# Four gated linear-attention mixers, layer norms and squared-ReLU feed-forward

A Trainium2 kernel in Tile, and a series of changes to it. Each change is traced through the code, then its result is given.

The kernel takes four prompt blocks of 512 tokens, with 32 decode tokens carried along, through input projections, four recurrent mixers, an output projection, layer norms and a feed-forward part. Each large product is three TensorE matmuls on F32R halves `hi` and `lo` of the operands, and `w_pump` loads and splits the weights ahead of them. Python generators emit the work: the main line issues the matmuls, short tasks empty PSUM, and the streams `ma` and `mb` run the mixers, the tasks and streams being stepped by `tick` against a modelled clock `R.clock`. Tiles come from tagged pools with fixed slot counts, and the framework derives the semaphores from the reads and writes. The clock decides when a generator is stepped, while the order of steps inside one generator is fixed by its code.

## The inputs

The reference program's inputs, by name, type and shape:

~~~text
x_prompt: float32 [1, 2048, 1024]
x_sample: float32 [8, 4, 1024]
state_a_conv: float32 [1, 8, 3, 768]
state_a_ssm: float32 [1, 8, 4, 64, 64]
state_b_conv: float32 [1, 8, 3, 512]
state_b_ssm: float32 [1, 8, 4, 64, 64]
state_c_ssm: float32 [1, 8, 4, 64, 64]
state_d_cmem: float32 [1, 8, 4, 64, 64]
state_d_nvec: float32 [1, 8, 4, 64]
state_d_mstab: float32 [1, 8, 4]
emb_ln_g: float32 [1024]
emb_ln_b: float32 [1024]
lb_logits_c: float32 [1, 256]
w_in: float32 [1, 1024, 3860]
conv_a_w: float32 [1, 4, 768]
conv_a_b: float32 [1, 768]
a_log_a: float32 [1, 4]
dt_bias_a: float32 [1, 4]
norm_a_g: float32 [1, 256]
conv_b_w: float32 [1, 4, 512]
conv_b_b: float32 [1, 512]
a_log_b: float32 [1, 4]
dt_bias_b: float32 [1, 4]
d_skip_b: float32 [1, 4]
norm_b_g: float32 [1, 256]
norm_c_g: float32 [1, 256]
i_bias_d: float32 [1, 4]
f_bias_d: float32 [1, 4]
norm_d_g: float32 [1, 256]
w_out: float32 [1, 1024, 1024]
ln1_g: float32 [1, 1024]
ln1_b: float32 [1, 1024]
w_up: float32 [1, 1024, 4096]
w_down: float32 [1, 4096, 1024]
ln2_g: float32 [1, 1024]
ln2_b: float32 [1, 1024]
~~~

## The kernel

This version passes the check below. Parts that the changes do not touch are left out, as marked.

~~~python
from collections import deque
from contextlib import ExitStack
import numpy as np
import concourse.bass as bass
import concourse.tile as tile
from concourse import mybir
from concourse._compat import with_exitstack
F32 = mybir.dt.float32
F32R = mybir.dt.float32r
I32 = mybir.dt.int32
U32 = mybir.dt.uint32
AF = mybir.ActivationFunctionType
ALU = mybir.AluOpType
AX = mybir.AxisListType
PSUM = bass.MemoryType.PSUM
DRAM = bass.MemoryType.DRAM
D = 1024
NB = 4
TB = 512
ND = 32
NTM = TB + ND
CPB = TB // 128
FFB = 8
EPS = 1e-6
ALPHA = 2.0 ** 0.25
NEG = -1e30
BIG = 1e30
FDEC = 1
NG = 45
EARLY_P = 6
EARLY_W = 1
SLACK = 0.0
SLACK_E = 0.3
PUNITS = ([("rows", "", 0, 0)] + [("copy", "C", i, i) for i in range(2)] + [("copy", "C", i, 6 + i) for i in range(2)]
# ... lines 35 to 38 left out
NPU = len(PUNITS)
PCOL = {}
def _pcols():
    n = 0
    for name, k in (("cAw", 24), ("cAb", 6), ("cBw", 16), ("cBb", 4), ("nA", 2), ("nB", 2), ("nC", 2), ("nD", 2),
                    ("dsk", 2), ("lbl", 2), ("eg", 8), ("eb", 8), ("l1g", 8), ("l1b", 8),
                    ("gbias", 1), ("alog", 1), ("ibias", 1)):
        PCOL[name] = n
        n += k
    return n
NPAR = _pcols()
CCOL = {}
def _ccols():
    n = 0
    for name, k in (("ident", 128), ("cmask", 128), ("nlm1", 128), ("lmt", 6 * 64), ("lmc", 6 * 64),
                    ("bones", 128), ("ones", 128), ("hsel", 2), ("sgn", 1), ("dmask", 32), ("rmask", 32),
                    ("mb", 128), ("mj", 8)):
        CCOL[name] = n
        n += k
    return n
NCON = _ccols()
# ... lines 60 to 62 left out
    def put(name, a, rows=128):
        c[:rows, CCOL[name]:CCOL[name] + a.shape[1]] = a
# ... lines 65 to 93 left out
    def __init__(self, gen):
        self.gen = gen
        self.ready = 0.0
        self.base = 0.0
        self.last = None
        self.end = 0.0
class _Run:
    def __init__(self):
        self.evac = []
        self.streams = {}
        self.clock = {"pe": 0.0, "act": 0.0, "dve": 0.0, "pool": 0.0, "dma": 0.0}
        self.main = _Task(None)
        self.cur = self.main
        self.moved = False
    def add(self, name, gen):
        self.streams.setdefault(name, deque()).append(_Task(gen))
    def start(self, gen):
        g = _Task(gen)
        if self._adv(g):
            self.evac.append(g)
# ... lines 114 to 128 left out
    def cost(self, eng, dur, lat):
        g, c = self.cur, self.clock
        t0 = c[eng]
        if g is not self.main:
            t0 = max(t0, g.base)
            if g.last is not None and g.last != eng:
                t0 = max(t0, g.end)
        c[eng] = t0 + dur
        if g is not self.main:
            g.last = eng
            g.end = max(t0 + dur + lat, g.end)
            g.ready = max(g.ready, g.end)
    def hold(self, us):
        g = self.cur
        g.ready = max(g.ready, self.clock["pe"]) + us
    def tick(self, fast=False):
        self.moved = False
        def ok(g, slack):
            return fast or g.ready <= self.clock["pe"] + slack
        self.evac = [g for g in list(self.evac) if not ok(g, SLACK_E) or self._adv(g)]
        for q in self.streams.values():
            if q and ok(q[0], SLACK) and not self._adv(q[0]):
                q.popleft()
    def until(self, cond):
        n = 0
        while not cond():
            self.tick()
            if not self.moved:
                t = [g.ready for g in self.evac] + [q[0].ready for q in self.streams.values() if q]
                self.clock["pe"] = max([self.clock["pe"] + 0.05] + ([min(t)] if t else []))
            n += 1
            assert n < 20000
class _Eng:
    def __init__(self, run, name, eng, cost):
        self.__dict__.update(_run=run, _name=name, _eng=eng, _cost=cost)
    def __getattr__(self, fn):
        f = getattr(self._eng, fn)
        def call(*a, **k):
            r = f(*a, **k)
            out = k["out"] if "out" in k else a[0]
            n = 1
            for x in out.shape[1:]:
                n *= x
            self._run.cost(self._name, self._cost(fn, n, out, k), 0.15)
            return r
        return call
def _pe_cost(fn, n, out, k):
    if fn == "transpose":
        return 0.107
    if k["lhsT"].dtype == F32R:
        return n * 0.000417
    return max(n, out.shape[0]) * 0.00084
def _dve_cost(fn, n, out, k):
    return 0.06 + n * (0.00625 if fn == "reciprocal" else 0.0021 if fn == "tensor_tensor_scan" else 0.00106)
def _act_cost(fn, n, out, k):
    return 0.09 + n * 0.0008
def _pool_cost(fn, n, out, k):
    return 0.08 + n * {"tensor_tensor": 0.0024, "tensor_scalar": 0.0013, "tensor_copy": 0.0036}.get(fn, 0.001)
def _stagger(gens, gap):
# ... lines 188 to 202 left out
def kernel_body(ctx: ExitStack, tc: tile.TileContext, t):
    nc = tc.nc
    R = _Run()
    cst = ctx.enter_context(tc.tile_pool(name="cst", bufs=1))
    sb1 = ctx.enter_context(tc.tile_pool(name="sb1", bufs=1))
    sb2 = ctx.enter_context(tc.tile_pool(name="sb2", bufs=2))
    sb3 = ctx.enter_context(tc.tile_pool(name="sb3", bufs=3))
    gp = ctx.enter_context(tc.tile_pool(name="gp", bufs=NG))
    sb4 = ctx.enter_context(tc.tile_pool(name="sb4", bufs=4))
    a2p = ctx.enter_context(tc.tile_pool(name="a2p", bufs=6))
    a1p = ctx.enter_context(tc.tile_pool(name="a1p", bufs=7))
    b2p = ctx.enter_context(tc.tile_pool(name="b2p", bufs=3))
    b1p = ctx.enter_context(tc.tile_pool(name="b1p", bufs=12))
    psd = ctx.enter_context(tc.tile_pool(name="psd", bufs=4, space=PSUM))
    psa = ctx.enter_context(tc.tile_pool(name="psa", bufs=2, space=PSUM))
    psb = ctx.enter_context(tc.tile_pool(name="psb", bufs=2, space=PSUM))
    drp = ctx.enter_context(tc.tile_pool(name="drp", bufs=1, space=DRAM))
    V = _Eng(R, "dve", nc.vector, _dve_cost)
    S = _Eng(R, "act", nc.scalar, _act_cost)
    G = _Eng(R, "pool", nc.gpsimd, _pool_cost)
    T = _Eng(R, "pe", nc.tensor, _pe_cost)
    mult, add, sub = ALU.mult, ALU.add, ALU.subtract
    vmax, vmin = ALU.max, ALU.min
    def dma(out, in_):
        nc.sync.dma_start(out=out, in_=in_)
        R.cost("dma", 0.55, 2.5)
    def A(out, in_, func, scale=1.0, bias=0.0):
        S.activation(out=out, in_=in_, func=func, scale=scale, bias=bias)
    def ln(out, in_, scale=1.0, bias=0.0):
        A(out, in_, AF.Ln, scale, bias)
    def ex(out, in_, scale=1.0, bias=0.0):
        A(out, in_, AF.Exp, scale, bias)
    def cp(out, in_, scale=1.0):
        A(out, in_, AF.Copy if scale == 1.0 else AF.Identity, scale)
    def tt(out, a, b, op, eng=None):
        (eng or V).tensor_tensor(out=out, in0=a, in1=b, op=op)
    def ts(out, a, s1, op0, s2=None, op1=None, eng=None):
        if op1 is None:
            (eng or V).tensor_scalar(out=out, in0=a, scalar1=s1, scalar2=None, op0=op0)
        else:
            (eng or V).tensor_scalar(out=out, in0=a, scalar1=s1, scalar2=s2, op0=op0, op1=op1)
    def stt(out, a, s, b, op0, op1):
        V.scalar_tensor_tensor(out=out, in0=a, scalar=s, in1=b, op0=op0, op1=op1)
    def tvp(n):
        now = max(R.clock["pe"], R.cur.ready)
        v = max(R.clock["dve"], now) + _dve_cost("tensor_tensor", n, None, None)
        g = max(R.clock["pool"], now) + _pool_cost("tensor_tensor", n, None, None)
        return G if g < v else V
    def cpv(out, in_, n):
        now = max(R.clock["pe"], R.cur.ready)
        if max(R.clock["act"], now) + _act_cost("", n, None, None) <= max(R.clock["dve"], now) + _dve_cost("", n, None, None):
            cp(out, in_)
        else:
            V.tensor_copy(out, in_)
    def bcf(ap, n):
        a = ap.unsqueeze(len(ap.shape))
        return a.to_broadcast(list(ap.shape) + [n])
    def bc1(ap, n):
        a = ap.unsqueeze(1)
        return a.to_broadcast([ap.shape[0], n] + list(ap.shape[1:]))
    def mm(out, lhsT, rhs, start=True, stop=True):
        T.matmul(out, lhsT=lhsT, rhs=rhs, start=start, stop=stop)
    def g2(dt=F32):
        return gp.tile([128, NTM], dt, tag="g", name="g")
    def _sub(pool, tag, width):
        def f(*shape):
            n = 1
            for x in shape:
                n *= x
            x = pool.tile([128, width], F32, tag=tag, name=tag)[:, 0:n]
            if len(shape) == 2:
                x = x.rearrange("p (a b) -> p a b", a=shape[0])
            elif len(shape) == 3:
                x = x.rearrange("p (a b c) -> p a b c", a=shape[0], b=shape[1])
            return x
        return f
    ta2 = _sub(a2p, "a2", 512)
    ta1 = _sub(a1p, "a1", 256)
    tb2 = _sub(b2p, "b2", 512)
    tb1 = _sub(b1p, "b1", 260)
    ctx.enter_context(tc.manual_schedule())
    nc.scalar.preload_act_table_set("natural_log_exp_and_others")
    con = cst.tile([128, NCON], F32, name="con")
    par = cst.tile([128, NPAR], F32, name="par")
    dma(con, t["consts"])
    dma(par, t["params"])
    lng = cst.tile([128, D], F32, name="lng")
    lnb = cst.tile([128, D], F32, name="lnb")
    def C(name, n, off=0, rows=128):
        return con[0:rows, CCOL[name] + off:CCOL[name] + off + n]
    def PR(name, i=0, rows=128):
        return par[0:rows, PCOL[name] + i:PCOL[name] + i + 1]
    ident = C("ident", 128)
    ones = C("ones", 128)
    bones = C("bones", 128)
    def tr(out, in_, k=128):
        T.transpose(out=out, in_=in_, identity=con[0:k, CCOL["ident"]:CCOL["ident"] + k])
    kzA = cst.tile([128, 4, 128], F32, name="kzA")
    kzD = cst.tile([128, 4, 128], F32, name="kzD")
    SA = cst.tile([128, 2, 2, 64], F32, name="SA")
    SB = cst.tile([128, 2, 2, 64], F32, name="SB")
    SC = cst.tile([128, 2, 2, 64], F32, name="SC")
    SD = cst.tile([128, 2, 2, 65], F32, name="SD")
    for z in (kzA, kzD, SA, SB, SC, SD):
        G.memset(z, 0.0)
    haloA = [cst.tile([128, 3], F32, name=f"haloA{i}") for i in range(6)]
    haloB = [cst.tile([128, 3], F32, name=f"haloB{i}") for i in range(4)]
    for z in haloA + haloB:
        G.memset(z, 0.0)
    epsT = cst.tile([128, 1], F32, name="epsT")
    G.memset(epsT, EPS)
    gb = cst.tile([16, 1], F32, name="gb")
    tt(gb, PR("gbias", 0, 16), C("sgn", 1, 0, 16), mult)
    negA = cst.tile([16, 1], F32, name="negA")
    ex(negA, PR("alog", 0, 16))
    ts(negA, negA, -1.0, mult)
    m0 = cst.tile([16, 8], F32, name="m0")
    dma(m0, t["m_init"])
    mprev = cst.tile([16, 1], F32, name="mprev")
    G.memset(mprev, 0.0)
    lbt = cst.tile([128, 2], F32, name="lbt")
    lb1 = cst.tile([128, 2], F32, name="lb1")
    lmx = cst.tile([128, 2], F32, name="lmx")
    lse = cst.tile([128, 2], F32, name="lse")
    lbl = par[:, PCOL["lbl"]:PCOL["lbl"] + 2]
    ts(lmx, lbl, NEG, vmax)
    tt(lse, lbl, lmx, sub)
    ex(lse, lse)
    lsum = cst.tile([128, 2], F32, name="lsum")
    ts(lsum, lse, 0.0, add)
    V.reciprocal(out=lsum, in_=lsum)
    tt(lse, lse, lsum, mult)
    tt(lbt, lse, lse, sub)
    ts(lb1, lbt, -1.0, mult, 1.0, add)
    hTd = [drp.tile([128, 8, TB], F32, name=f"hTd{b}") for b in range(NB)]
    yTd = [drp.tile([128, 8, TB], F32, name=f"yTd{b}") for b in range(NB)]
    hTx = drp.tile([128, 8, ND], F32, name="hTx")
    yTx = drp.tile([128, 8, ND], F32, name="yTx")
    UD_ = {}
    for b in range(NB):
        UD_[b] = {g: drp.tile([CPB, 128, k, 128], F32, name=f"U{g}{b}") for g, k in (("A", 8), ("B", 6), ("C", 10), ("D", 8))}
    UX = {g: drp.tile([128, k, ND], F32, name=f"X{g}") for g, k in (("A", 8), ("B", 6), ("C", 10), ("D", 8))}
    RB = [drp.tile([2, 16, TB], F32, name=f"RB{b}") for b in range(NB)]
    RBx = drp.tile([2, 16, ND], F32, name="RBx")
    units = []
    wst = {"nload": 0, "nsplit": 0, "cur": 0}
    raws, his = {}, {}
    def w_pump():
        cur = wst["cur"]
        while wst["nload"] < min(cur + 5, len(units)):
            i = wst["nload"]
            w = sb4.tile([128, 4, 128], F32, tag="wraw", name="wraw")
            dma(w, units[i])
            raws[i] = w
            wst["nload"] += 1
            if wst["nsplit"] < min(cur + 3, wst["nload"]):
                w_split()
        while wst["nsplit"] < min(cur + 3, len(units)):
            w_split()
    def w_split():
        i = wst["nsplit"]
        w = raws.pop(i)
        hi = sb4.tile([128, 4, 128], F32R, tag="whi", name="whi")
        lo = sb4.tile([128, 4, 128], F32R, tag="wlo", name="wlo")
        cpv(hi, w, 512)
        tt(lo, w, hi.bitcast(F32), sub, tvp(512))
        his[i] = (hi, lo)
        wst["nsplit"] += 1
    def pieces(nt):
        if nt <= 512:
            return [(psd.tile([128, 512], F32, tag="d", name="pd"), 0, nt)]
        h = nt // 2
        return [(psd.tile([128, 512], F32, tag="d", name="pd"), 0, h), (psd.tile([128, 512], F32, tag="d", name="pd"), h, nt - h)]
    def gemm(ps, xs):
        nk = len(xs)
        first = True
        for k0 in range(0, nk, 4):
            w_pump()
            hi, lo = his.pop(wst["cur"])
            wst["cur"] += 1
            for kk in range(4):
                xh, xl = xs[k0 + kk]
                last = k0 + kk == nk - 1
                seq = ((hi, xh), (lo, xh), (hi, xl))
                for n, (w, x) in enumerate(seq):
                    for p, c0, cn in ps:
# ... lines 389 to 391 left out
    def segs(ps, nt):
        out = []
        for p, c0, cn in ps:
            out.append((p[:, 0:cn], c0, c0 + cn))
        return out
    def rstd_small(dst, var, n, w, scale=1.0):
        l = sb2.tile([128, w], F32, tag="rsl", name="rsl")
        ln(l[:n], var, scale, epsT[:n])
        ex(dst, l[:n], -0.5)
    def ln_rs(mv, n, w):
        rs = sb4.tile([128, w], F32, tag=f"brs{w}", name="brs")
        v = sb4.tile([128, w], F32, tag=f"bv{w}", name="bv")
        y2 = sb4.tile([128, w], F32, tag=f"by2{w}", name="by2")
        nm = sb4.tile([128, w], F32, tag=f"bnm{w}", name="bnm")
# ... lines 406 to 413 left out
        return rs, nm
    done = {"h": set(), "P": set(), "mix": set(), "ln1": set(), "ln2": set()}
    hT = {}
    XS = {}
    pend = {}
    accs = {}
    def split_kt(st, k, nt):
        hi = g2(F32R)
        lo = g2(F32R)
        cpv(hi[:, 0:nt], st[:, 0:nt], nt)
        tt(lo[:, 0:nt], st[:, 0:nt], hi[:, 0:nt].bitcast(F32), sub, tvp(nt))
        return hi, lo
    def split_next(key):
        if not pend[key]:
            return
        k, st, nt = pend[key].popleft()
        XS[key].append(split_kt(st, k, nt))
    def queue_set(key, tiles, nt):
        pend[key] = deque((k, x, nt) for k, x in enumerate(tiles))
        XS[key] = []
    def fin_set(key):
        R.until(lambda: key in pend)
        while pend[key]:
            split_next(key)
        return XS.pop(key)
    def affine_t(out, p, k, g, b_, i):
        if i % 2:
            A(out, p, AF.Identity, PR(g, k), PR(b_, k))
        else:
            ts(out, p, PR(g, k), mult, PR(b_, k), add)
    def ln0_start():
# ... lines 445 to 452 left out
        for (src, n), x in zip(tiles, xs):
            st = sb2.tile([128, 2, 6], F32, tag="bst", name="bst")
            for half in range(2):
                V.bn_stats(out=st[:n, half, :], in_=x[half][:n, 0:512])
            mv = sb2.tile([128, 1, 2], F32, tag="bmv", name="bmv")
# ... lines 458 to 461 left out
        px = psa.tile([128, 512], F32, tag="a", name="pa_")
        hT[0] = []
        for k in range(8):
            half, j = k // 4, k % 4
            p = psd.tile([128, 512], F32, tag="d", name="pd")
# ... lines 467 to 472 left out
            hT[0].append(h)
            hi, lo = g2(F32R), g2(F32R)
            if k % 2:
                V.tensor_copy(hi, h)
            else:
                cp(hi, h)
            tt(lo, h, hi.bitcast(F32), sub)
            XS.setdefault(("P", 0), []).append((hi, lo))
            dma(hTd[0][:, k, :], h[:, 0:TB])
            dma(hTx[:, k, :], h[:, TB:NTM])
    def ln0(b):
        hT[b] = [g2() for _ in range(8)]
        def one(i):
# ... lines 486 to 491 left out
            st = sb2.tile([128, 2, 6], F32, tag="bst", name="bst")
            for half in range(2):
                V.bn_stats(out=st[:, half, :], in_=x[half][:, 0:512])
            mv = sb2.tile([128, 1, 2], F32, tag="bmv", name="bmv")
# ... lines 496 to 503 left out
            for half in range(2):
                p = psd.tile([128, 512], F32, tag="d", name="pd")
# ... lines 506 to 531 left out
    def load_kt(src, srcx, k, nt):
        st = g2()
        dma(st[:, 0:TB], src[:, k, :])
        if nt > TB:
            dma(st[:, TB:nt], srcx[:, k, :])
        return st
    TSB = {}
    def sgm(z, nt):
        a = g2()
        V.tensor_scalar(out=a[:, 0:nt].bitcast(I32), in0=z[:, 0:nt].bitcast(I32), scalar1=0x7fffffff, scalar2=None, op0=ALU.bitwise_and)
        yield None
        ex(a[:, 0:nt], a[:, 0:nt], -1.0)
        ln(a[:, 0:nt], a[:, 0:nt], 1.0, 1.0)
        yield None
        stt(a[:, 0:nt], z[:, 0:nt], 0.0, a[:, 0:nt], vmin, sub)
        yield None
        ex(a[:, 0:nt], a[:, 0:nt])
        yield a
    def store_u(b, g, slot, z, nt):
        dma(UD_[b][g][:, :, slot, :].rearrange("c p t -> p c t"), z[:, 0:TB].rearrange("p (c t) -> p c t", c=CPB))
        if nt > TB:
            dma(UX[g][:, slot, :], z[:, TB:nt])
    def evac_copy(ps, nt, scale=1.0):
        z = g2()
        for p, a, e in segs(ps, nt):
            cp(z[:, a:e], p, scale)
        return z
    def u_copy(b, ps, nt, g, slot, scale=1.0):
        z = evac_copy(ps, nt, scale)
        R.hold(1.0)
        yield
        store_u(b, g, slot, z, nt)
# ... lines 564 to 577 left out
    def u_conv(b, ps, nt, g, j):
# ... lines 579 to 584 left out
        if nt > TB:
            rx = sb2.tile([128, 8, 7], F32, tag="prx", name="prx")
# ... lines 587 to 650 left out
    RW = cst.tile([128, NTM], F32, name="RW")
    G.memset(RW, 0.0)
    def u_rows(b, ps, nt):
# ... lines 654 to 701 left out
        nM, rsr, al, wl = s2, pl, z, it
        tt(nM[w], g_[w], m_[w], sub)
        tt(al[w], it[w], g_[w], sub)
        for c in range(CPB):
            sl = slice(c * 128, c * 128 + 128)
# ... lines 707 to 709 left out
        if nt > TB:
            tt(v8(rsr), v8(nM), bcf(m0, 4), add)
            tt(v8(wl), v8(al), bcf(v8(nM)[:, :, 3], 4), add)
        yield
        V.tensor_copy(mprev, m_[:, TB - 1:TB])
        cp(rw[32:48, 0:nt], al[w])
        cp(rw[64:80, 0:nt], m_[w])
        cp(rw[96:112, 0:nt], wl[w])
        yield
        yield
# ... lines 720 to 728 left out
        pp = psd.tile([128, 512], F32, tag="d", name="pd")
# ... lines 730 to 732 left out
        if nt > TB:
            px = psd.tile([128, 512], F32, tag="d", name="pd")
            tr(px[0:ND, 0:128], rw[:, TB:nt])
        todo = [("p", pp, 128, CPB)] + ([("x", px, ND, 1)] if nt > TB else [])
        for nm, q, n, cc in todo:
            qv = q[:n, 0:cc * 128].rearrange("p (c k) -> p c k", c=cc)
            tsb = cst.tile([128, cc, 16], F32, name=f"tsb{b}{nm}")
            be = cst.tile([128, cc, 4], F32, name=f"be{b}{nm}")
            eg = cst.tile([128, cc, 4], F32, name=f"eg{b}{nm}")
            we = cst.tile([128, cc, 12], F32, name=f"we{b}{nm}")
            em = cst.tile([128, cc, 4], F32, name=f"em{b}{nm}")
            cp(tsb[:n, :, 0:4], qv[:, :, 4:8])
            cp(tsb[:n, :, 4:16], qv[:, :, 32:44])
            ex(be[:n], qv[:, :, 12:16], -1.0)
            ex(eg[:n], tsb[:n, :, 4:8], -1.0)
# ... lines 748 to 750 left out
    def u_gen(b, u, ps, nt):
        kind, g, i, slot = PUNITS[u]
        if kind == "rows":
            return u_rows(b, ps, nt)
        if kind == "cf":
            return u_cf(b, ps, nt, i)
        if kind == "conv":
            return u_conv(b, ps, nt, g, i)
        if kind == "copy":
            return u_copy(b, ps, nt, g, slot, 0.125 if (g, slot) in (("D", 2), ("D", 3)) else 1.0)
        return u_gate(b, ps, nt, g, slot, None if g == "B" else PR("n" + g, i), g in "AB")
    class MC:
        pass
    def chunk(b, c, dec):
# ... lines 765 to 768 left out
        if dec:
# ... lines 770 to 773 left out
            c = 0
            m.mask = C("dmask", 32, 0, 32)
            m.yT = yTx
        else:
# ... lines 778 to 780 left out
            q = TSB[(b, "p")]
            m.mask = C("cmask", 128)
            m.yT = yTd[b][:, :, c * 128:c * 128 + 128]
        n = m.n
        m.tsb, m.be, m.eg, m.we, m.em = (x[:n, c, :] for x in q)
        return m
    def loadE(m, k0):
        E = m.t2(4, 128)
        n = m.n
        dma(E[:n, :, 0:n], m.rb[k0:k0 + 4, :].partition_broadcast(n))
        return E
    def maskE(m, E):
        n = m.n
        tt(E[:n, :, 0:n], E[:n, :, 0:n], bc1(m.mask, 4), add, tvp(4 * n))
    def expE(m, E, k0):
        n = m.n
        for k in range(4):
            ex(E[:n, k, 0:n], E[:n, k, 0:n], 1.0, m.tsb[:, 4 + k0 + k:5 + k0 + k])
    def load_rs(m, k0):
        if m.dec:
            e = m.t1(4, ND)
            dma(e, m.rs[k0:k0 + 4, :].partition_broadcast(128))
        else:
            e = m.t1(2, 128)
            for h in range(2):
                dma(e[64 * h:64 * h + 64], m.rs[k0 + h:k0 + 4:2, :].partition_broadcast(64))
        return e
    def dup(m, src):
        d = m.t1(4, ND)
        for p_ in range(2):
            for i in range(2):
                for h in range(2):
                    dma(d[64 * p_:64 * p_ + 64, 2 * i + h, :], src[64 * h:64 * h + 64, i, :])
        return d
    def xpand(m, q):
        x = m.t2(4, 4, ND)
        mb = C("mb", 128).rearrange("p (b t) -> p b t", b=4)
        for b2 in range(4):
            tt(x[:, b2], q, bc1(mb[:, b2, :], 4), mult, tvp(128))
        return x
    def decay_x(e):
        dc = sb2.tile([128, 4, 4], F32, tag="xdc", name="xdc")
        for p_ in range(2):
            sl = slice(64 * p_, 64 * p_ + 64)
            ev = e[sl].rearrange("p k (b a t) -> p b k a t", a=2, t=4)
            V.tensor_copy(dc[sl], ev[:, :, :, p_, 3])
        return dc
    def load_st(src, w):
        out = []
        for i in range(2):
            x = g2()[:, 0:8 * w].rearrange("p (b k v) -> p b k v", b=2, k=4)
            dma(x, src[:, 2 * i:2 * i + 2])
            out += [x[:, 0], x[:, 1]]
        return out
    def state_x(m, psp, st_in, st_out, kTM, kper, rhs, dc, w):
        n = m.n
        mj = C("mj", 8, 0, ND).rearrange("p (b a) -> p b a", b=4)
        for b2 in range(4):
            kx = m.t2(4, 2, 64)[0:ND]
            for k in range(4):
                tt(kx[:, k], bc1(kper(k), 2), bcf(mj[:, b2, :], 64), mult, tvp(128))
            p = psp()
            pv = p[:, 0:4 * w].rearrange("p (k v) -> p k v", k=4)
            for k in range(4):
                mm(pv[:, k, :], kx[:, k].rearrange("p a c -> p (a c)"), rhs[:n, k, :])
            yield
            tt(st_in[b2], st_in[b2], bcf(dc[:, b2, :], w), mult)
            tt(st_in[b2], st_in[b2], pv, add)
            dma(st_out[:, b2], st_in[b2])
            yield
    def rms_y(m, o4, psp, gate, y):
# ... lines 852 to 854 left out
        ss = sb2.tile([128, 4], F32, tag="ss", name="ss")
        yield
        V.tensor_reduce(out=ss[:n], in_=sq[:n], axis=AX.X, op=add)
        rs = sb2.tile([128, 4], F32, tag="rs", name="rs")
        rstd_small(rs[:n], ss[:n], n, 4, 1.0 / 64)
        yield
        tt(sq[:n], o4, bcf(rs[:n], 64), mult)
        yield
        p = psp()
# ... lines 864 to 867 left out
    def pa():
        return psa.tile([128, 512], F32, tag="a", name="pa_")
    def pb():
        return psb.tile([128, 512], F32, tag="b", name="pb_")
    def st_update(Sx, dec, p, w):
        d = bcf(dec, 2 * w)
        sv = Sx.rearrange("p i h v -> p i (h v)")
        tt(sv, sv, d, mult)
        pv = p[:, 0:4 * w].rearrange("p (i h v) -> p i h v", i=2, h=2)
        for h in range(2):
            sl = slice(64 * h, 64 * h + 64)
            tt(Sx[sl, :, h, :], Sx[sl, :, h, :], pv[sl, :, h, :], add)
    def f4(x):
        return x.rearrange("p h v -> p (h v)")
    def gen_A(m):
# ... lines 883 to 886 left out
        la = sb1.tile([128, 6, 128], F32, tag="laA", name="laA")
# ... lines 888 to 891 left out
        E = loadE(m, 0)
# ... lines 893 to 899 left out
        yield
        q_ = la[:, 0:2, 0:n]
        k_ = la[:, 2:4, 0:n]
        maskE(m, E)
        p = pa()
# ... lines 905 to 909 left out
        kv = ta2(2, 4, 64)
        cp(kv[:n].rearrange("p a h v -> p (a h v)"), p[:n])
        kT, vT = kv[:, 0], kv[:, 1]
        pk = pa()
        for h in range(4):
            mm(pk[:n, h * n:h * n + n], kz[:, h, 0:n], k_[:, h // 2, :])
        yield
        pq = pa()
        for h in range(4):
            mm(pq[:n, h * n:h * n + n], kz[:, h, 0:n], q_[:, h // 2, :])
        U = ta2(4, 128)
        for h in range(4):
            stt(U[:n, h, 0:n], pk[:n, h * n:h * n + n], m.be[:, h:h + 1], E[:n, h, 0:n], mult, mult)
        X = ta2(4, 128)
        tt(X[:n, :, 0:n], U[:n, :, 0:n], bc1(C("nlm1", n, 0, n), 4), mult, tvp(512))
        tt(X[:n, :, 0:n], X[:n, :, 0:n], bc1(C("ident", n, 0, n), 4), add, tvp(512))
        yield
        at = E
        tt(at[:n, :, 0:n], pq[:n, 0:4 * n].rearrange("p (h r) -> p h r", h=4), E[:n, :, 0:n], mult)
        yield
        px = pa()
        for h in range(4):
            tr(px[:n, h * n:h * n + n], X[:n, h, 0:n], n)
        yield
        Tm = ta2(4, 128)
        cp(Tm[:n, :, 0:n], px[:n, 0:4 * n].rearrange("p (h r) -> p h r", h=4))
        lv = (2,) if dec else (2, 4, 8, 16, 32, 64)
        nh = n // 2
        for li, s in enumerate(lv):
# ... lines 939 to 944 left out
            Q = ta1(4, 64)
            lm = C("lmt", nh, 64 * li, n)
            tt(Q[:n, :, 0:nh], pQ[:n, 0:4 * nh].rearrange("p (h r) -> p h r", h=4), bc1(lm, 4), mult)
            yield
            pR = pa()
# ... lines 950 to 952 left out
            tf = tv[:, :, :, 0, :]
            tt(tf, tf, pR[:n, 0:4 * nh].rearrange("p (h b s) -> p h b s", h=4, s=s), sub)
            yield
            px = pa()
# ... lines 957 to 959 left out
            X = ta2(4, 128)
            cp(X[:n, :, 0:n], px[:n, 0:4 * n].rearrange("p (h r) -> p h r", h=4))
        ps_ = pa()
        if dec:
            kx = xpand(m, kd)
            yield
            for k in range(4):
                for b2 in range(4):
                    mm(ps_[:n, k * 64:k * 64 + 64], kx[:, b2, k, :], st[b2][:, k, :], b2 == 0, b2 == 3)
            tt(qd, qd, er, mult)
            qx = xpand(m, qd)
        else:
            for i in range(2):
                mm(ps_[:, i * 128:i * 128 + 128], k_[:, i, :], SA[:, i].rearrange("p h v -> p (h v)"))
            qe = ta1(2, 128)
            tt(qe, q_, er, mult)
        yield
        rh = ta1(4, 64)
        tt(rh[:n], ps_[:n, 0:256].rearrange("p (h v) -> p h v", h=4), bcf(m.eg, 64), mult)
        tt(rh[:n], vT[:n], rh[:n], sub)
        yield
        pu = pa()
# ... lines 982 to 984 left out
        u = ta1(4, 64)
        tt(u[:n], pu[:n, 0:256].rearrange("p (h v) -> p h v", h=4), bcf(m.be, 64), mult)
        ud = ta1(4, 64)
        tt(ud[:n], u[:n], bcf(m.we[:, 0:4], 64), mult)
        yield
        po = pa()
        y = ta1(2, 128)
        if dec:
            for k in range(4):
                for b2 in range(4):
                    mm(po[:n, k * 64:k * 64 + 64], qx[:, b2, k, :], st[b2][:, k, :], b2 == 0, False)
                mm(po[:n, k * 64:k * 64 + 64], at[:n, k, 0:n], u[:n, k, :], False, True)
            yield from state_x(m, pa, st, t["sa_ssm"], kT, lambda k: kT[:n, k, :], ud, decay_x(er), 64)
# ... lines 998 to 1010 left out
    def gen_B(m):
# ... lines 1012 to 1014 left out
        la = sb1.tile([128, 8, 128], F32, tag="laC", name="laC")[:, 0:4]
# ... lines 1016 to 1019 left out
        E = loadE(m, 4)
# ... lines 1021 to 1042 left out
        dt2 = m.tsb[:, 0:4].rearrange("p (i g) -> p i g", g=2)
        tt(xd[:n], p[:n, 0:256].rearrange("p (g i v) -> p i g v", g=2, i=2), bcf(dt2, 64), mult)
        bT = tb1(128)
        cp(bT[:n], p[:n, 256:384])
        at = E
        Ev = E[:n, :, 0:n].rearrange("p (i g) r -> p i g r", g=2)
# ... lines 1049 to 1051 left out
        we2 = m.we[:, 4:8].rearrange("p (i g) -> p i g", g=2)
        tt(xw[:n], xd[:n], bcf(we2, 64), mult)
        xd4 = xd.rearrange("p i g v -> p (i g) v")
        xw4 = xw.rearrange("p i g v -> p (i g) v")
        po = pb()
        if dec:
            qd = tb1(4, ND)
            tt(qd.rearrange("p (i g) r -> p i g r", g=2), bc1(cd, 2), er.rearrange("p (i g) r -> p i g r", g=2), mult)
            qx = xpand(m, qd)
            yield
            for k in range(4):
                for b2 in range(4):
                    mm(po[:n, k * 64:k * 64 + 64], qx[:, b2, k, :], st[b2][:, k, :], b2 == 0, False)
                mm(po[:n, k * 64:k * 64 + 64], at[:n, k, 0:n], xd4[:n, k, :], False, True)
            bv = bT[:n].rearrange("p (g c) -> p g c", g=2)
            yield from state_x(m, pb, st, t["sb_ssm"], None, lambda k: bv[:, k % 2, :], xw4, decay_x(er), 64)
        else:
            ce = tb1(2, 128)
            tt(ce, bc1(la[:, 3, :], 2), er, mult)
            yield
            for i in range(2):
# ... lines 1073 to 1079 left out
        oT = tb1(2, 2, 64)
        cp(oT[:n], po[:n, 0:256].rearrange("p (i g v) -> p g i v", i=2, g=2))
        yield
        pt = pb()
# ... lines 1084 to 1107 left out
    def gen_C(m):
# ... lines 1109 to 1111 left out
        la = sb1.tile([128, 8, 128], F32, tag="laC", name="laC")
        dma(la[:, :, 0:n], m.U["C"][:, 0:8, :])
        zt = tb1(2, 128)
        dma(zt[:, :, 0:n], m.U["C"][:, 8:10, :])
        q_, g_, k_, v_ = (la[:, 2 * j:2 * j + 2, 0:n] for j in range(4))
        if dec:
            qd = dup(m, m.U["C"][:, 0:2, :])
            gd = dup(m, m.U["C"][:, 2:4, :])
            st = load_st(t["c_ssm_in"], 64)
        yield
        p = pb()
        for j in range(2):
            tr(p[:n, j * 128:j * 128 + 128], la[:, 6 + j, 0:n])
        qk = tb1(2, 128)
        tt(qk[:, :, 0:n], q_, k_, mult, tvp(256))
        yield
        vT = tb1(4, 64)
        cp(f4(vT)[:n], p[:n, 0:256])
        pd = pb()
        for i in range(2):
            mm(pd[:n, 2 * i:2 * i + 2], qk[:, i, 0:n], C("hsel", 2))
        yield
        dg = sb2.tile([128, 4], F32, tag="dgC", name="dgC")
        V.tensor_copy(dg[:n], pd[:n, 0:4])
        at = tb2(4, 128)
        yield
        for h in range(4):
            ts(at[:n, h, 0:n], C("ident", n, 0, n), dg[:n, h:h + 1], mult)
        lv = (1, 2) if dec else (1, 2, 4, 8, 16, 32, 64)
        nh = n // 2
        def level(li, s):
            e_ = tb1(2, 128)
            for i in range(2):
                evi = e_[:, i, 0:n].rearrange("p (b e s) -> p b e s", e=2, s=s)
                gvi = la[:, 2 + i, 0:n].rearrange("p (b e s) -> p b e s", e=2, s=s)
                gm = gvi[:, :, 0, s - 1]
                tt(evi[:, :, 0, :], bcf(gm, s), gvi[:, :, 0, :], sub, tvp(64))
                tt(evi[:, :, 1, :], gvi[:, :, 1, :], bcf(gm, s), sub, tvp(64))
            yield
            ex(e_[:, :, 0:n], e_[:, :, 0:n])
            yield
            qz = kzD[:, :, 64 * (li % 2):64 * (li % 2) + 64].rearrange("p (i h) r -> p i h r", i=2)
            qv = la[:, 0:2, 0:n].rearrange("p i (b e s) -> p i b e s", e=2, s=s)
            ev = e_[:, :, 0:n].rearrange("p i (b e s) -> p i b e s", e=2, s=s)
            for h in range(2):
                sl = slice(64 * h, 64 * h + 64)
                tt(qz[sl, :, h, 0:nh].rearrange("p i (b s) -> p i b s", s=s), qv[sl, :, :, 1, :], ev[sl, :, :, 1, :], mult)
            tt(e_[:, :, 0:n], k_, e_[:, :, 0:n], mult)
            yield
            pl = pb()
# ... lines 1162 to 1172 left out
            else:
                mk = bc1(C("lmc", nh, 64 * li, n).bitcast(U32), 4).rearrange("p h (b s) -> p h b s", s=s)
                V.copy_predicated(out=av, mask=mk, data=pv)
        yield from _stagger([level(li, s) for li, s in enumerate(lv)], 1)
        po = pb()
        y = tb1(2, 128)
        kb = tb1(2, 128)
        if dec:
            g4 = la[:, 2:4, 0:n].rearrange("p i (b t) -> p i b t", t=4)
            for i in range(2):
                tt(kb[:, i, 0:n].rearrange("p (b t) -> p b t", t=4), bcf(g4[:, i, :, 3], 4), g4[:, i], sub)
            yield
            ex(kb[:, :, 0:n], kb[:, :, 0:n])
# ... lines 1186 to 1189 left out
        else:
# ... lines 1191 to 1194 left out
            dc = sb2.tile([128, 2], F32, tag="dcC", name="dcC")
            yield
            V.tensor_copy(dc, qe[:, :, 127])
            tt(qe, qe, q_, mult)
        tt(kb[:, :, 0:n], kb[:, :, 0:n], k_, mult)
        yield
        pk = pb()
        for i in range(2):
            tr(pk[:n, i * 128:i * 128 + 128], kb[:, i, 0:n])
        if dec:
            for k in range(4):
                for b2 in range(4):
                    mm(po[:n, k * 64:k * 64 + 64], qx[:, b2, k, :], st[b2][:, k, :], b2 == 0, False)
                mm(po[:n, k * 64:k * 64 + 64], at[:n, k, 0:n], vT[:n, k, :], False, True)
        else:
# ... lines 1210 to 1214 left out
        kT = tb1(4, 64)
        cp(f4(kT)[:n], pk[:n, 0:256])
        yield
        if dec:
            yield from state_x(m, pb, st, t["sc_ssm"], None, lambda k: kT[:n, k, :], vT, decay_x(gd), 64)
        else:
# ... lines 1221 to 1223 left out
            yield
            st_update(SC, dc, pS, 64)
        yield from rms_y(m, po[:n, 0:256].rearrange("p (h v) -> p h v", h=4), pb, zt, y)
        m.store(4, y)
    def gen_D(m):
# ... lines 1229 to 1232 left out
        la = sb1.tile([128, 8, 128], F32, tag="laC", name="laC")[:, 0:6]
# ... lines 1234 to 1237 left out
        E = loadE(m, 8)
# ... lines 1239 to 1291 left out
        dn = sb2.tile([128, 4], F32, tag="dnD", name="dnD")
# ... lines 1293 to 1302 left out
    def mix_stream(which):
# ... lines 1304 to 1315 left out
        def begin(i):
            b, c, dec, f, mark = jobs[i]
            m = chunk(b, c, dec)
            def store(k, y):
                def go(ready):
                    R.cur.ready = ready
                    R.hold(1.0)
                    yield
                    dma(m.yT[:, k:k + 2, :], y[:, :, 0:m.n])
                    if mark:
                        done["mix"].add(mark)
                R.start(go(R.cur.ready))
# ... lines 1328 to 1333 left out
        for i in range(len(jobs)):
            g = nxt
            nxt = None
            if g is None:
                while jobs[i][0] not in done["P"]:
                    yield
                g = begin(i)
            R.cur.ready = max(R.cur.ready, g.ready)
            yield
            for mark in g.gen:
# ... lines 1344 to 1352 left out
    def u_wrap(b, g):
        yield from g
        npd[b] += 1
        if npd[b] == NPU:
            done["P"].add(b)
    npd = {b: 0 for b in range(NB)}
    def do_P(b, xs, nt):
        for u in range(NPU):
            ps = pieces(nt)
            gemm(ps, xs)
            R.start(u_wrap(b, u_gen(b, u, ps, nt)))
    def w_evac(ps, nt, acc, st):
        for p, a, e in segs(ps, nt):
            stt(acc[:, a:e], st[:, a:e], ALPHA, p, mult, add)
        yield
    def do_W(b, xs, nt):
        acc = accs[b] = []
        st = deque(load_kt(hTd[b], hTx, d, nt) for d in range(2))
        for d in range(8):
            if d + 2 < 8:
                st.append(load_kt(hTd[b], hTx, d + 2, nt))
            ps = pieces(nt)
            gemm(ps, xs)
            acc.append(g2())
            R.start(w_evac(ps, nt, acc[d], st.popleft()))
    def tok_tiles(nt):
        out = [(i * 128, 128) for i in range(CPB)]
        if nt > TB:
            out.append((TB, ND))
        return out
    def to_tm(acc, c0, n, x, mv):
        st = sb2.tile([128, 2, 6], F32, tag="bst", name="bst")
        for half in range(2):
            p = psd.tile([128, 512], F32, tag="d", name="pd")
            for j in range(4):
                tr(p[:n, j * 128:j * 128 + 128], acc[half * 4 + j][:, c0:c0 + n])
            cp(x[half][:n, 0:512], p[:n])
            V.bn_stats(out=st[:n, half, :], in_=p[:n])
            yield
        V.bn_aggr(out=mv[:n, 0, :], in_=st[:n])
    def ln1(b, nt):
        acc = accs[b]
        def one(c0, n):
            x = [g2(), g2()]
            mv = sb2.tile([128, 1, 2], F32, tag="bmv", name="bmv")
# ... lines 1398 to 1403 left out
            for half in range(2):
                p = psd.tile([128, 512], F32, tag="d", name="pd")
# ... lines 1406 to 1413 left out
    def ln2(b, nt):
        acc = accs[b]
        def one(c0, n):
            x = [g2(), g2()]
            mv = sb2.tile([128, 1, 2], F32, tag="bmv", name="bmv")
# ... lines 1419 to 1421 left out
            for half in range(2):
                xv = x[half][:n, 0:512]
                hs = slice(half * 512, half * 512 + 512)
                stt(xv, xv, mv[:n, 0, 0:1], lng[:n, hs], sub, mult)
                stt(xv, xv, rs[:n], lnb[:n, hs], mult, add)
                if c0 < TB:
                    dma(t["y_prompt"][b * TB + c0:b * TB + c0 + n, hs], xv)
                else:
                    dma(t["y_sample"][:, hs], xv)
                yield
        yield from _stagger([one(*x) for x in tok_tiles(nt)], 3)
        done["ln2"].add(b)
    def r_evac(ps, nt, out):
        r = g2()
        for p, a, e in segs(ps, nt):
            A(r[:, a:e], p, AF.Relu)
        yield
        tt(r[:, 0:nt], r[:, 0:nt], r[:, 0:nt], mult, tvp(nt))
        hi = g2(F32R)
        cpv(hi[:, 0:nt], r[:, 0:nt], nt)
        lo = g2(F32R)
        tt(lo[:, 0:nt], r[:, 0:nt], hi[:, 0:nt].bitcast(F32), sub, tvp(nt))
        out.append((hi, lo))
    def d_evac(ps, nt, acc, first):
        for p, a, e in segs(ps, nt):
            if first:
                stt(acc[:, a:e], acc[:, a:e], ALPHA, p, mult, add)
            else:
                tt(acc[:, a:e], acc[:, a:e], p, add)
        yield
    def f_nt(b):
        return NTM if b == FDEC else TB
# ... lines 1454 to 1462 left out
        def up(c):
            ps = pieces(nt)
            gemm(ps, xs)
            R.start(r_evac(ps, nt, r2[c]))
# ... lines 1467 to 1482 left out
    def fill_units():
        P = lambda: [units.extend([t["w_in_u"][u, 0], t["w_in_u"][u, 1]]) for u in range(NPU)]
        W = lambda: [units.extend([t["w_out_u"][d, 0], t["w_out_u"][d, 1]]) for d in range(8)]
# ... lines 1486 to 1501 left out
    R.add("ma", mix_stream("a"))
    R.add("mb", mix_stream("b"))
    for b in range(NB):
        if b:
# ... lines 1506 to 1519 left out
_OUT = {
# ... lines 1521 to 1526 left out
_KP = [0, 2, 1, 3]
# ... lines 1528 to 1540 left out
    def unit(x):
        nk = x.shape[0] // 512
        return f(x.reshape(nk, 4, 128, -1, 128).transpose(3, 0, 2, 1, 4))
# ... lines 1544 to 1548 left out
    def put(name, v):
        p[:v.shape[0], PCOL[name]:PCOL[name] + v.shape[1]] = v
    def tl(v):
        return v.reshape(-1, 128).T
# ... lines 1553 to 1573 left out
    def st(x):
        return f(x.reshape(4, 2, 4, 64, -1).transpose(1, 3, 0, 2, 4).reshape(128, 4, 4, -1))
# ... lines 1576 to 1581 left out
    def ps(x):
        y = np.stack([x[64 * h:64 * h + 64, :, h] for h in range(2)])
        return np.ascontiguousarray(y.transpose(2, 0, 1, 3).reshape(1, 1, 4, 64, -1))
    def ss(x):
        return np.ascontiguousarray(x.reshape(2, 64, 4, 4, -1).transpose(2, 0, 3, 1, 4).reshape(1, 8, 4, 64, -1))
# ... lines 1587 to 1596 left out
def kernel(**inputs):
# ... lines 1598 to 1602 left out
    for name, a in lay.items():
        arrays[f"in_{name}_dram"] = a
        t[name] = nc.dram_tensor(f"in_{name}_dram", a.shape, mybir.dt.from_np(a.dtype), kind="ExternalInput").ap()
    for name, shape in _OUT.items():
        t[name] = nc.dram_tensor(f"out_{name}_dram", shape, F32, kind="ExternalOutput").ap()
# ... lines 1608 to 1612 left out
~~~

## The check

Each version is built for the chip and then run in the instruction-level simulator with its race detector on. The run must end, and the outputs must be finite and agree with the reference within bounds. A version can fail by a data race (a PSUM bank conflict among them), a semaphore race, a deadlock, NaN or inf, wrong values, a read of memory that it has not written, or a refusal by the build. The simulator fills memory that was never written with NaN and refuses most reads of bytes that still belong to an earlier tile. Tile gives a tile its slot at its first write; tiles of one tag take their slots in the order in which the code first writes them, while other ready work may be reordered; a deadlock over slots is found when the kernel is built.

## Change 1, to the kernel above

This one passes the check and is taken as given; a later change starts from it.

~~~diff
--- before.py
+++ after.py
@@ -1145,8 +1145,8 @@
                 evi = e_[:, i, 0:n].rearrange("p (b e s) -> p b e s", e=2, s=s)
                 gvi = la[:, 2 + i, 0:n].rearrange("p (b e s) -> p b e s", e=2, s=s)
                 gm = gvi[:, :, 0, s - 1]
-                tt(evi[:, :, 0, :], bcf(gm, s), gvi[:, :, 0, :], sub, tvp(64))
-                tt(evi[:, :, 1, :], gvi[:, :, 1, :], bcf(gm, s), sub, tvp(64))
+                tt(evi[:, :, 0, :], bcf(gm, s), gvi[:, :, 0, :], sub, G)
+                tt(evi[:, :, 1, :], gvi[:, :, 1, :], bcf(gm, s), sub, G)
             yield
             ex(e_[:, :, 0:n], e_[:, :, 0:n])
             yield
@@ -1436,11 +1436,11 @@
         for p, a, e in segs(ps, nt):
             A(r[:, a:e], p, AF.Relu)
         yield
-        tt(r[:, 0:nt], r[:, 0:nt], r[:, 0:nt], mult, tvp(nt))
+        tt(r[:, 0:nt], r[:, 0:nt], r[:, 0:nt], mult, G)
         hi = g2(F32R)
-        cpv(hi[:, 0:nt], r[:, 0:nt], nt)
+        cp(hi[:, 0:nt], r[:, 0:nt])
         lo = g2(F32R)
-        tt(lo[:, 0:nt], r[:, 0:nt], hi[:, 0:nt].bitcast(F32), sub, tvp(nt))
+        tt(lo[:, 0:nt], r[:, 0:nt], hi[:, 0:nt].bitcast(F32), sub)
         out.append((hi, lo))
     def d_evac(ps, nt, acc, first):
         for p, a, e in segs(ps, nt):
~~~

## Change 2, on top of change 1

~~~diff
--- before.py
+++ after.py
@@ -243,17 +243,6 @@
             (eng or V).tensor_scalar(out=out, in0=a, scalar1=s1, scalar2=s2, op0=op0, op1=op1)
     def stt(out, a, s, b, op0, op1):
         V.scalar_tensor_tensor(out=out, in0=a, scalar=s, in1=b, op0=op0, op1=op1)
-    def tvp(n):
-        now = max(R.clock["pe"], R.cur.ready)
-        v = max(R.clock["dve"], now) + _dve_cost("tensor_tensor", n, None, None)
-        g = max(R.clock["pool"], now) + _pool_cost("tensor_tensor", n, None, None)
-        return G if g < v else V
-    def cpv(out, in_, n):
-        now = max(R.clock["pe"], R.cur.ready)
-        if max(R.clock["act"], now) + _act_cost("", n, None, None) <= max(R.clock["dve"], now) + _dve_cost("", n, None, None):
-            cp(out, in_)
-        else:
-            V.tensor_copy(out, in_)
     def bcf(ap, n):
         a = ap.unsqueeze(len(ap.shape))
         return a.to_broadcast(list(ap.shape) + [n])
@@ -364,8 +353,8 @@
         w = raws.pop(i)
         hi = sb4.tile([128, 4, 128], F32R, tag="whi", name="whi")
         lo = sb4.tile([128, 4, 128], F32R, tag="wlo", name="wlo")
-        cpv(hi, w, 512)
-        tt(lo, w, hi.bitcast(F32), sub, tvp(512))
+        cp(hi, w)
+        tt(lo, w, hi.bitcast(F32), sub, G)
         his[i] = (hi, lo)
         wst["nsplit"] += 1
     def pieces(nt):
@@ -420,8 +409,11 @@
     def split_kt(st, k, nt):
         hi = g2(F32R)
         lo = g2(F32R)
-        cpv(hi[:, 0:nt], st[:, 0:nt], nt)
-        tt(lo[:, 0:nt], st[:, 0:nt], hi[:, 0:nt].bitcast(F32), sub, tvp(nt))
+        if k % 2:
+            cp(hi[:, 0:nt], st[:, 0:nt])
+        else:
+            V.tensor_copy(hi[:, 0:nt], st[:, 0:nt])
+        tt(lo[:, 0:nt], st[:, 0:nt], hi[:, 0:nt].bitcast(F32), sub)
         return hi, lo
     def split_next(key):
         if not pend[key]:
@@ -791,7 +783,7 @@
         return E
     def maskE(m, E):
         n = m.n
-        tt(E[:n, :, 0:n], E[:n, :, 0:n], bc1(m.mask, 4), add, tvp(4 * n))
+        tt(E[:n, :, 0:n], E[:n, :, 0:n], bc1(m.mask, 4), add, G)
     def expE(m, E, k0):
         n = m.n
         for k in range(4):
@@ -816,10 +808,10 @@
         x = m.t2(4, 4, ND)
         mb = C("mb", 128).rearrange("p (b t) -> p b t", b=4)
         for b2 in range(4):
-            tt(x[:, b2], q, bc1(mb[:, b2, :], 4), mult, tvp(128))
+            tt(x[:, b2], q, bc1(mb[:, b2, :], 4), mult, G)
         return x
     def decay_x(e):
-        dc = sb2.tile([128, 4, 4], F32, tag="xdc", name="xdc")
+        dc = sb1.tile([128, 4, 4], F32, tag="xdc", name="xdc")
         for p_ in range(2):
             sl = slice(64 * p_, 64 * p_ + 64)
             ev = e[sl].rearrange("p k (b a t) -> p b k a t", a=2, t=4)
@@ -838,7 +830,7 @@
         for b2 in range(4):
             kx = m.t2(4, 2, 64)[0:ND]
             for k in range(4):
-                tt(kx[:, k], bc1(kper(k), 2), bcf(mj[:, b2, :], 64), mult, tvp(128))
+                tt(kx[:, k], bc1(kper(k), 2), bcf(mj[:, b2, :], 64), mult, G)
             p = psp()
             pv = p[:, 0:4 * w].rearrange("p (k v) -> p k v", k=4)
             for k in range(4):
@@ -921,8 +913,8 @@
         for h in range(4):
             stt(U[:n, h, 0:n], pk[:n, h * n:h * n + n], m.be[:, h:h + 1], E[:n, h, 0:n], mult, mult)
         X = ta2(4, 128)
-        tt(X[:n, :, 0:n], U[:n, :, 0:n], bc1(C("nlm1", n, 0, n), 4), mult, tvp(512))
-        tt(X[:n, :, 0:n], X[:n, :, 0:n], bc1(C("ident", n, 0, n), 4), add, tvp(512))
+        tt(X[:n, :, 0:n], U[:n, :, 0:n], bc1(C("nlm1", n, 0, n), 4), mult, G)
+        tt(X[:n, :, 0:n], X[:n, :, 0:n], bc1(C("ident", n, 0, n), 4), add, G)
         yield
         at = E
         tt(at[:n, :, 0:n], pq[:n, 0:4 * n].rearrange("p (h r) -> p h r", h=4), E[:n, :, 0:n], mult)
@@ -1123,7 +1115,7 @@
         for j in range(2):
             tr(p[:n, j * 128:j * 128 + 128], la[:, 6 + j, 0:n])
         qk = tb1(2, 128)
-        tt(qk[:, :, 0:n], q_, k_, mult, tvp(256))
+        tt(qk[:, :, 0:n], q_, k_, mult, G)
         yield
         vT = tb1(4, 64)
         cp(f4(vT)[:n], p[:n, 0:256])
~~~

The change deletes `tvp` and `cpv`, names a fixed engine at each printed place that called them, and moves the `xdc` tile of `decay_x` from `sb2` to `sb1`. Two things are to be checked: whether no call of `tvp` or `cpv` remains anywhere in the kernel, and whether each `xdc` tile has had its last read in `state_x` issued before either mixer stream writes the next one.

The printed calls of `tvp` and `cpv` number ten in the version it starts from: two each in `w_split`, `split_kt` and for `X` in `gen_A`, and one each in `maskE`, `xpand`, `state_x` and `gen_C`. The diff rewrites all ten, so no printed line calls a deleted name.

`sb1` has `bufs=1`, so the tag `xdc` has one slot for both streams. `decay_x` fills the tile with two `V.tensor_copy` calls. `state_x` reads `dc` once per `b2`, on `V`, and suspends seven times before the fourth read.

`tick` steps the heads of `ma` and `mb` in turn. With one stream suspended inside `state_x`, nothing printed keeps the other from reaching its own `decay_x` and issuing its copy. One slot is held and none is free; the release needs the first stream's remaining reads, which are issued later on the same engine. The Trainium skill's page on PSUM calls VectorE's queue strict FIFO. Under `tc.manual_schedule()`, which keeps each engine's instructions in the written order, the reads stand behind the copy, the copy waits for the reads, and the build stops in a deadlock on `xdc`.

Verdict: it deadlocks.

Result: the version deadlocked.

~~~text
DeadlockException: Deadlock detected!
Tile xdc_8341 (needed by I-8342, InstTensorCopy from kernel.py::167) is waiting for a slot of tag 'xdc' (without tag= or offset=, a tile's tag is its name) of pool 'sb1' (bufs=1); all of that tag's slots are held by xdc_8017.
If the tiles on a line above must be live at the same time, raise bufs= for their tag or give some of them another tag.
  line 1600, in kernel: with tile.TileContext(nc) as tc:
~~~

## Change 3, to the kernel above

~~~diff
--- before.py
+++ after.py
@@ -816,10 +816,10 @@
         x = m.t2(4, 4, ND)
         mb = C("mb", 128).rearrange("p (b t) -> p b t", b=4)
         for b2 in range(4):
-            tt(x[:, b2], q, bc1(mb[:, b2, :], 4), mult, tvp(128))
+            tt(x[:, b2], q, bc1(mb[:, b2, :], 4), mult, G)
         return x
     def decay_x(e):
-        dc = sb2.tile([128, 4, 4], F32, tag="xdc", name="xdc")
+        dc = sb1.tile([128, 4, 4], F32, tag="xdc", name="xdc")
         for p_ in range(2):
             sl = slice(64 * p_, 64 * p_ + 64)
             ev = e[sl].rearrange("p k (b a t) -> p b k a t", a=2, t=4)
~~~

The change fixes the products in `xpand` to `G` and allocates the `xdc` tile of `decay_x` from `sb1` in place of `sb2`. Two things are to be checked: whether every `q` that `xpand` reads on `G` is an SBUF tile already written, and whether the last read of one `xdc` tile in `state_x` is issued before the other mixer stream's `decay_x` writes its own.

`xpand` reads `q` and the constant `mb` and writes an `m.t2` tile. `gen_B` passes a `tb1` tile written by the `tt` just above, `dup` yields tiles filled by DMA, and the replaced `tvp(128)` could already return `G` for every caller. The products on `G` read written SBUF tiles.

`decay_x(er)` is evaluated as an argument, so both `V.tensor_copy` writes of `xdc` precede the first step of `state_x`. Its four reads are spread over `b2` 0 to 3, each after a `yield`: seven suspensions lie between write and last read. `gen_A` with `pa`, and `gen_B` and `gen_C` with `pb`, draw on this tag, which in `sb1` has one slot.

One stream pauses between these reads, and nothing printed keeps `tick` from then bringing the other to its `decay_x`. Its copy enters VectorE's queue and waits for the only slot. That slot is freed by the first stream's remaining `tt` reads, issued afterwards on VectorE. `tc.manual_schedule()` keeps VectorE's instructions in the written order, so copy and reads wait for each other: a deadlock.

Verdict: it deadlocks.

Result: the version deadlocked.

~~~text
DeadlockException: Deadlock detected!
Tile xdc_8417 (needed by I-8418, InstTensorCopy from kernel.py::167) is waiting for a slot of tag 'xdc' (without tag= or offset=, a tile's tag is its name) of pool 'sb1' (bufs=1); all of that tag's slots are held by xdc_8251.
If the tiles on a line above must be live at the same time, raise bufs= for their tag or give some of them another tag.
  line 1608, in kernel: with tile.TileContext(nc) as tc:
~~~

## Change 4, to the kernel above

~~~diff
--- before.py
+++ after.py
@@ -838,7 +838,7 @@
         for b2 in range(4):
             kx = m.t2(4, 2, 64)[0:ND]
             for k in range(4):
-                tt(kx[:, k], bc1(kper(k), 2), bcf(mj[:, b2, :], 64), mult, tvp(128))
+                tt(kx[:, k], bc1(kper(k), 2), bcf(mj[:, b2, :], 64), mult, G)
             p = psp()
             pv = p[:, 0:4 * w].rearrange("p (k v) -> p k v", k=4)
             for k in range(4):
@@ -921,8 +921,8 @@
         for h in range(4):
             stt(U[:n, h, 0:n], pk[:n, h * n:h * n + n], m.be[:, h:h + 1], E[:n, h, 0:n], mult, mult)
         X = ta2(4, 128)
-        tt(X[:n, :, 0:n], U[:n, :, 0:n], bc1(C("nlm1", n, 0, n), 4), mult, tvp(512))
-        tt(X[:n, :, 0:n], X[:n, :, 0:n], bc1(C("ident", n, 0, n), 4), add, tvp(512))
+        tt(X[:n, :, 0:n], U[:n, :, 0:n], bc1(C("nlm1", n, 0, n), 4), mult, G)
+        tt(X[:n, :, 0:n], X[:n, :, 0:n], bc1(C("ident", n, 0, n), 4), add, G)
         yield
         at = E
         tt(at[:n, :, 0:n], pq[:n, 0:4 * n].rearrange("p (h r) -> p h r", h=4), E[:n, :, 0:n], mult)
~~~

The change fixes to `G` the `kx` products in `state_x` and the two operations that build `X` from `U` in `gen_A`. Two things are to be checked: whether what `kper` returns in each caller, and every other operand moved to `G`, lies in SBUF, and whether the interleaving that `R.clock` now yields lets the `a2p`, `b2p` and `sb2` slots be released before their next writers need them.

`kper` returns `kT[:n, k, :]`, part of the `ta2` tile `kv`, in `gen_A`. In `gen_B` it returns a view of `bT` and in `gen_C` one of `kT`, both `tb1` tiles that `cp` filled from PSUM. `mj`, `nlm1` and `ident` are columns of `con`, and `U` is a `ta2` tile that `stt` wrote on `V`. All these operands on `G` are SBUF, and `tvp(128)` could already return `G` for a caller that is left out.

When `X` is written, `E`, `kv` and `U` are held, so it is the fourth of six `a2p` tiles. Each `kx` is written and read by its four matmuls before the next `yield`, so one suffices. In `gen_B` the matmuls on `at` and `qx` are issued before `state_x` starts, which leaves their `b2p` slots releasable.

`xdc` has two slots in `sb2`. A stream holds one `dc` from `decay_x` through the fourth read, inside a single `yield from state_x`, and there are two streams: two of two. Whatever order `R.clock` gives, no write traced here needs a slot whose release is issued after it.

Verdict: it passes the check.

Result: the version passed the check.
